# A change to a kernel

A Trainium2 kernel in raw Bass. Each change is traced through the code before it is run; then its result is given, and at the end why.

## The inputs

From the reference program:

~~~python
D_MODEL = 1024
BATCH = 1
SEQ = 128
DEPTH = 2
DEC_BATCH = 1
DEC_SEQ = 512
PAST_LEN = 128
GRID_W = 64
N_MIXERS = 2
N_ATTN_LAYERS = (DEPTH + 1) // 2
N_SSM_LAYERS = DEPTH // 2
N_HEADS = 16
N_KV_HEADS = 4
HEAD_DIM = 64
Q_WIDTH = N_HEADS * HEAD_DIM
KV_WIDTH = N_KV_HEADS * HEAD_DIM
WINDOW = 128
BLOCK = 128
ROPE_BASE = 10000.0
SSM_WIDTH = D_MODEL
SSM_GROUP = 16
N_GROUPS = SSM_WIDTH // SSM_GROUP
STATE = 64
SSM_CHUNK = 128
D_FF = -(-8 * D_MODEL // (3 * 256)) * 256
DN_ALPHA = (2 * DEPTH) ** 0.25
DN_BETA = (8 * DEPTH) ** -0.25
LN_EPS = 1e-5
NEG_INF = -1e30
kernel_name = "hybrid_swa_s5_diffusion_step"
~~~

The reference program's inputs, by name, type and shape:

~~~text
x_prompt: float32 [1, 128, 1024]
x_sample: float32 [1, 512, 1024]
cache_k: float32 [1, 1, 128, 4, 64]
cache_v: float32 [1, 1, 128, 4, 64]
state_ssm_re: float32 [1, 1, 2, 64, 64]
state_ssm_im: float32 [1, 1, 2, 64, 64]
c: float32 [1, 1024]
c_ctx: float32 [1024]
w_ada: float32 [2, 1024, 6144]
b_ada: float32 [2, 6144]
ln_g: float32 [2, 2, 1024]
ln_b: float32 [2, 2, 1024]
w_qkv: float32 [1, 1024, 1536]
w_o: float32 [1, 1024, 1024]
attn_sink: float32 [1, 16]
ssm_w_in: float32 [1, 1024, 1024]
ssm_lam_re: float32 [1, 2, 64, 64]
ssm_lam_im: float32 [1, 2, 64, 64]
ssm_log_dt: float32 [1, 2, 64]
ssm_b_re: float32 [1, 2, 64, 64, 16]
ssm_b_im: float32 [1, 2, 64, 64, 16]
ssm_c_re: float32 [1, 2, 64, 16, 64]
ssm_c_im: float32 [1, 2, 64, 16, 64]
ssm_d: float32 [1, 1024]
ssm_w_glu: float32 [1, 1024, 2048]
ssm_w_out: float32 [1, 1024, 1024]
ffn_w1: float32 [2, 1024, 2816]
ffn_w3: float32 [2, 1024, 2816]
ffn_w2: float32 [2, 2816, 1024]
~~~

## The kernel

This version passes the check below. Parts that the changes do not touch are left out, as marked.

~~~python
from contextlib import ExitStack, nullcontext
import numpy as np
import concourse.bass as bass
from concourse import mybir
ACT = mybir.ActivationFunctionType
ALU = mybir.AluOpType
F32 = mybir.dt.float32
F32R = mybir.dt.float32r
P = 128
D = 1024
KT = D // P
CTX = 128
LAT = 512
TOK = CTX + LAT
HALF = TOK // 2
# ... lines 16 to 18 left out
HD = 64
GROUPS = 64
GCH = 16
STATE = 64
CHUNK = 8
NCHUNK = TOK // CHUNK
CCH = CTX // CHUNK
LCH = LAT // CHUNK
ALPHA = 4.0 ** 0.25
LN_EPS = 1e-5
SCALE = HD ** -0.5
NEG = -1e30
SLOTS = 4
# ... lines 32 to 34 left out
assert sum(_n for _, _n in PHASES) * P == FF
# ... lines 36 to 41 left out
BASE, COUNT = {}, {}
_at = 0
for _name, _n in STAGES:
    BASE[_name], COUNT[_name] = _at, _n
# ... lines 46 to 68 left out
def host_constants():
# ... lines 70 to 81 left out
    for p in range(P):
        axis, half, f = (p % HD) // 32, (p % 32) // 16, p % 16
# ... lines 84 to 88 left out
        self.eng, self.sem, self.n, self.i, self.per = eng, sem, 0, None, 0
# ... lines 90 to 100 left out
def hybrid_step(nc, I, O):
    ctx = ExitStack()
    with ctx:
        def psum(name, shape):
            return ctx.enter_context(nc.psum_tensor(name, shape, F32))
        def sem(name):
            return ctx.enter_context(nc.semaphore(name))
        top = [((nc.sbuf_base + 63) // 64) * 64]
        def place(name, shape, dt=F32, at=None):
            size = int(np.prod(shape[1:])) * 4
            size = (size + 31) // 32 * 32
            where = top[0] if at is None else at
            t = nc.alloc_sbuf_tensor_at(name, shape, dt, offset=where)
            if at is None:
                top[0] += size
            return t, where + size
        def sb(name, shape, dt=F32):
            return place(name, shape, dt)[0]
        X = sb("X", [P, KT, TOK])
# ... lines 120 to 122 left out
        IDENT = sb("IDENT", [P, P])
        MEANW = sb("MEANW", [P, P])
        ONE = sb("ONE", [P, 2])
        PV1 = sb("PV1", [P, P])
        PV2 = sb("PV2", [P, 56])
        MODS = sb("MODS", [P, 2, MODQ, 2])
# ... lines 129 to 134 stand in the diff
        MT = sb("MT", [P, 2, 2, P])
        XH = sb("XH", [P, KT, TOK], F32R)
        xl_at = top[0]
        XL = sb("XL", [P, KT, TOK], F32R)
        AR, AI = sb("AR", [P, 2, GROUPS]), sb("AI", [P, 2, GROUPS])
        H0, FINS = sb("H0", [P, 2, GROUPS]), sb("FINS", [P, 2, GROUPS])
        common_end = top[0]
# ... lines 142 to 144 left out
        HT, ffn_end = place("HT", [P, 2, TOK], at=e)
        ACC, e = place("ACC", [P, TOK], at=ffn_end - 4 * 4 * TOK)
        PIVOT, e = place("PIVOT", [P, TOK], at=e)
        SQA, _e = place("SQA", [P, 3, TOK], at=common_end + 12 * 4 * TOK)
        SQB, _e = place("SQB", [P, 3, TOK], at=xl_at + 4 * 4 * TOK)
        YT, e = place("YT", [P, 2, TOK], at=common_end + 2 * 4 * TOK)
        XM, e = place("XM", [P, 2, TOK], at=e)
        RSTD, e = place("RSTD", [P, TOK], at=e)
        RT, e = place("RT", [P, TOK], at=e)
        STD, ln_end = place("STD", [P, TOK], at=e)
# ... lines 155 to 161 left out
        S, e = place("S", [P, 8, 4 * P], at=e)
        PT, e = place("PT", [P, 4, 4, P], at=e)
        KN, _e = place("KN", [P, 2 * P], at=e - 4 * 2 * P)
# ... lines 165 to 172 left out
        Q1, _e = place("Q1", [P, CHUNK, 4, GCH], at=rows_at)
# ... lines 174 to 176 left out
        CT, e = place("CT", [P, 2, KT, P], at=e)
# ... lines 178 to 206 left out
        UT, _e = place("UT", [P, KT, TOK], at=common_end + 4 * KT * TOK)
# ... lines 208 to 210 left out
        BT, _e = place("BT", [P, 2, 8, 2, P], at=st_end)
# ... lines 212 to 217 left out
        B_SCR = nc.dram_tensor("b_scratch", (ITEMS, P, 8 * P), F32, kind="Internal").ap()
        C_SCR = nc.dram_tensor("c_scratch", (ITEMS, P, 8 * P), F32, kind="Internal").ap()
# ... lines 220 to 226 stand in the diff
        def halves(bank):
            return PS[:, bank:bank + 2, 0:HALF]
        def by_half(ap):
            return ap.rearrange("p (h t) -> p h t", h=2)
# ... lines 231 to 234 left out
        psum_free = sem("psum_free")
        silu_done = sem("silu_done")
        hid_hi = sem("hid_hi")
        hid_lo = sem("hid_lo")
# ... lines 239 to 244 stand in the diff
        attn_in = sem("attn_in")
        memset_done = sem("memset_done")
# ... lines 247 to 258 left out
        x_ready = sem("x_ready")
        xm_ready = sem("xm_ready")
# ... lines 261 to 271 stand in the diff
             "t", "kv", "qrot", "s", "max", "stat", "exp", "p", "tr", "pt", "pv", "oh", "ol")]
        ATTN_DMAS = 5
        (lam_in, ssm_in, ssm_a, ssm_v, ssm_t, bb_ready, g_ready, kern_ps, ks_copied, ks_ready, bp_ready, bt_ps, bt_ready,
# ... lines 275 to 281 left out
        u_out, u_in = [[sem(f"s5_u_{x}{half}") for half in range(2)] for x in ("out", "in")]
# ... lines 283 to 314 left out
        def load_turn(sp, name, i, first=False, after_ada=0):
# ... lines 316 to 328 left out
        def load_ada(sp, first, count, dense=None):
# ... lines 330 to 348 left out
        def split_hi(n, u, ada, first=False):
# ... lines 350 to 353 left out
        def split_lo(n, u):
            nc.vector.wait_ge(hi_ready, n + 1)
            nc.vector.tensor_tensor(WL[:, u], RAW[:, u], WH[:, u].bitcast(F32), ALU.subtract).then_inc(lo_ready, 1)
# ... lines 357 to 369 left out
        norm_after = [BASE["wo"] + 8, BASE["down02"] + 8, BASE["wout"] + 8, BASE["down12"] + 8]
        def pe_stage(pe, name, moving_h, moving_l, kt=KT, ready=None, count=0, paced=False):
            base = BASE[name]
            held = max(kt - 2, 0)
            normed = base + COUNT[name] in norm_after
# ... lines 375 to 381 left out
            def split_panel(n):
                if not isinstance(n, int) or n >= SLOTS:
                    pe.wait_ge(psum_free, n - SLOTS + 1)
                if item_in:
                    item = item_in.pop((n - base) % SLOTS, None)
                    if item is not None:
                        pe.wait_ge(ks_copied, 3 * item + 3)
                        pe.wait_ge(bt_ready, 2 * item + 2)
                pe.wait_ge(hi_ready, n + 1)
                pe.wait_ge(lo_ready, n + 1)
            if paced:
                for u in range(SLOTS):
                    split_panel(base + u)
                for k in range(held):
                    pe.wait_ge(ready, count + k + 1)
# ... lines 397 to 403 stand in the diff
                            pe.wait_ge(ready, count + k + 1)
                        tile(u, k)
                    if u == 0 and (name, 0) in ITEM_AT:
                        pe.wait_ge(psum_free, base)
# ... lines 408 to 414 stand in the diff
                ins.then_inc(pe_done, 1)
            def turn(i):
                for u in range(SLOTS):
                    if normed and u == 2:
                        pe.wait_ge(ln_pivot, norm_after.index(base + 8) + 1)
# ... lines 420 to 426 stand in the diff
                        pe_ssm_start(pe, u)
                    if isinstance(i, int) and u % 2 == 0:
                        pair = 2 * i + u // 2 + 1
                        if pair and (name, pair) in ITEM_AT:
                            pe.wait_ge(psum_free, base + 2 * pair + 2)
# ... lines 432 to 453 left out
        ADA_PARTS = [(0, 0, 2, 3, 0), (0, 2, 6, 7, 0), (1, 0, 2, 7, P), (1, 2, 6, 7, 0)]
# ... lines 455 to 463 left out
        def pool_ada(part):
            g = nc.gpsimd
            layer, first, end, bank, c0 = ADA_PARTS[part]
# ... lines 467 to 475 left out
            for s in range(2):
                for u in range(SLOTS):
                    row = (2 * u + s) * n
# ... lines 479 to 493 left out
        def pe_mods(pe, part):
            layer, first, end, bank, c0 = ADA_PARTS[part]
# ... lines 496 to 508 left out
        def pe_pivot(pe, q):
            pe.wait_ge(ln_sum, 2 * q + 1)
            for h in range(2):
                ins = nc.tensor.matmul(PS[:, 4 + h, 0:HALF], MEANW[:, :], ACC[:, HALF * h:HALF * h + HALF],
                                       start=True, stop=True)
            ins.then_inc(ln_mean, 1)
# ... lines 515 to 530 stand in the diff
        v_link = vchain.link
        def act_gated(name, func):
            base = BASE[name]
            def body(i, last):
                for c in range(2):
                    n = base + SLOTS * i + 2 * c
                    nc.scalar.wait_ge(pe_done, n + 1)
                    nc.scalar.activation(by_half(GT[:, c, :]), halves(4 * c), func).then_inc(silu_done, 1)
# ... lines 539 to 541 left out
                    nc.scalar.wait_ge(psum_free, n + 2)
                    nc.scalar.activation(HH[:, bass.ds(2 * i + c, 1), :].rearrange("p a t -> p (a t)"),
                                         HT[:, c, :], ACT.Copy).then_inc(hid_hi, 1)
# ... lines 545 to 547 left out
        def dve_gated(name, pairs_before):
            base = BASE[name]
# ... lines 550 to 570 left out
        def act_split_only(name):
            base = BASE[name]
# ... lines 573 to 579 left out
        def act_split_norm(name, q):
            a = nc.scalar
            base = BASE[name]
            more = base + COUNT[name] < PANELS
            def split(u):
# ... lines 585 to 591 stand in the diff
                if k >= 3:
                    a.wait_ge(ln_sqsum, 7 * q + k - 2)
                a.activation(squares(q)[:, k % 2 if k else 2, :], X[:, k, :], ACT.Square).then_inc(ln_sq, 1)
            for u in range(SLOTS):
                split_hi(base + u + SLOTS, u, ada=ada_before(name))
            a.wait_ge(memset_done, 3)
# ... lines 598 to 613 stand in the diff
            split(3)
            square(7)
        def stream_parts(permuted):
            if not permuted:
                return [(0, 0, slice(0, CTX), slice(0, CTX)), (1, 0, slice(CTX, HALF), slice(CTX, HALF)),
                        (1, 1, slice(0, HALF), slice(HALF, TOK))]
            return [(s, h, cs, h) for h in range(2) for s, cs in ((0, slice(0, CCH)), (1, slice(CCH, NCHUNK)))]
        def dve_residual(name, layer, gate):
            base = BASE[name]
            v = nc.vector
            def body(i, last):
                for u in range(SLOTS):
# ... lines 626 to 629 left out
                    for s, b, cols, where in stream_parts(layer == 1):
                        if layer == 0:
                            src, dst = PS[:, 2 * u + b, cols], tile[:, where]
                        else:
                            src = PS[:, 2 * u + b, 0:HALF].rearrange("p (t c) -> p t c", c=NCHUNK)[:, :, cols]
                            dst = tile[:, HALF * b:HALF * b + HALF].rearrange("p (t c) -> p t c", c=NCHUNK)[:, :, cols]
# ... lines 636 to 644 left out
        def dve_residual_norm(name, layer, gate, q):
            base = BASE[name]
            v = nc.vector
            more = base + COUNT[name] < PANELS
            def residual(k):
                v.wait_ge(pe_done, base + k + 1)
                col = MODS[:, layer, gate * KT + k, :]
                for s, b, cols, where in stream_parts(layer == 1):
                    if layer == 0:
                        src, dst = PS[:, 2 * (k % SLOTS) + b, cols], X[:, k, where]
                    else:
                        src = PS[:, 2 * (k % SLOTS) + b, 0:HALF].rearrange("p (t c) -> p t c", c=NCHUNK)[:, :, cols]
                        dst = X[:, k, HALF * b:HALF * b + HALF].rearrange("p (t c) -> p t c", c=NCHUNK)[:, :, cols]
                    ins = v.scalar_tensor_tensor(out=dst, in0=src, scalar=col[:, s:s + 1], in1=dst, op0=ALU.mult, op1=ALU.add)
                ins.then_inc(psum_free, 1)
            def add_to_sum(k):
# ... lines 661 to 667 stand in the diff
                v.wait_ge(ln_sqsum, 7 * q + k - 1) if 7 * q + k > 1 else None
                total = squares(q)[:, 2, :]
                v.tensor_tensor(total, total, squares(q)[:, k % 2, :], ALU.add).then_inc(ln_sqsum, 1)
            def split(u):
                if more:
# ... lines 673 to 716 stand in the diff
                for u in range(SLOTS):
                    n = base + SLOTS * i + u
                    nc.vector.wait_ge(pe_done, n + 1)
                    nc.vector.tensor_copy(by_half(dest[:, bass.ds(SLOTS * i + u, 1), :].rearrange("p a t -> p (a t)")),
                                          halves(2 * u)).then_inc(psum_free, 1)
# ... lines 722 to 724 left out
        def dve_mods(part):
            v = nc.vector
            layer, first, end, bank, c0 = ADA_PARTS[part]
# ... lines 728 to 736 left out
            v.tensor_tensor(MODS[:, layer, q], src, bias,
                            ALU.add).then_inc(mods_read, 1)
            v.wait_ge(mods_read, part + 1)
            for sixth in range(first, end):
# ... lines 741 to 743 left out
                if part and sixth % 3 == 1:
# ... lines 745 to 747 left out
                    v_link(v.tensor_tensor(shift, shift, FOLD[:, :, :], ALU.add))
                if sixth % 3 == 2:
                    v_link(v.tensor_scalar(cols, cols, 1.0 / ALPHA, None, ALU.mult))
        def perm_view(tile):
# ... lines 752 to 793 stand in the diff
            parts = []
            for s in range(2):
                if r == 1:
                    cols = slice(0, CTX) if s == 0 else slice(CTX, TOK)
# ... lines 798 to 803 left out
        def dve_normed(q, r, layer, shift):
            v = nc.vector
            def low(k):
                v.wait_ge(xm_ready, KT * r + k + 1)
                v.wait_ge(xh_ready, KT * r + k + 1)
# ... lines 809 to 815 stand in the diff
            scale(0)
            for k in range(KT):
                if k >= 2:
                    v.wait_ge(xl_ready, KT * r + k - 1)
                v.wait_ge(ln_y, KT * q + k + 1)
# ... lines 821 to 826 left out
                    low(0)
                if k < KT - 1:
# ... lines 829 to 834 stand in the diff
            for k in range(KT):
                a.wait_ge(ln_y, KT * q + k + 1)
                sc = MODS[:, layer, (shift + 1) * KT + k, :]
                sh = MODS[:, layer, shift * KT + k, :]
                for s, (src, dst) in enumerate(sections(r, k, XH[:, k, :])):
# ... lines 840 to 845 stand in the diff
                v.wait_ge(xh_ready, KT * r + k + 1)
                v.tensor_tensor(XL[:, k, :], XM[:, k % 2, :], XH[:, k, :].bitcast(F32), ALU.subtract).then_inc(xl_ready, 1)
            for k in range(KT):
# ... lines 849 to 853 left out
                for s in range(2):
                    cols = slice(0, CTX) if s == 0 else slice(CTX, TOK)
                    src, dst = X[:, k, cols], XM[:, k % 2, cols]
# ... lines 857 to 861 left out
        def act_high(r, k):
            a = nc.scalar
            a.wait_ge(xm_ready, KT * r + k + 1)
            a.activation(XH[:, k, :], XM[:, k % 2, :], ACT.Copy).then_inc(xh_ready, 1)
        def dve_norm_modulate(q, r, layer, shift):
            dve_norm(q)
# ... lines 868 to 875 stand in the diff
        HEADS_OF = [(j, h) for j in range(2) for h in range(2)]
# ... lines 877 to 882 left out
        def pe_attention_start(pe):
            pe.wait_ge(psum_free, qkv_end)
            pe.wait_ge(attn_in, 16 * ATTN_DMAS)
            t = lambda bank, col, src: nc.tensor.transpose(PS[:, bank, P * col:P * col + P], src, IDENT[:, :])
            for bank in range(2):
                for b in range(2):
                    for d in range(2):
                        c0 = CTX + P * (2 * bank + b)
# ... lines 891 to 925 left out
        def queries(block, B):
            first = 0 if block is None else block * P + CTX
# ... lines 928 to 1038 left out
        def pe_attention(pe):
            pe.wait_ge(att_kv, 5)
            pe_scores(pe, 0)
            for t, (block, B, pair) in enumerate(STEPS):
# ... lines 1043 to 1058 left out
                for k in range(kt):
                    val = VN[:, 0, :] if block is None else CV[:, :] if k == 0 else VN[:, first_key(block) + k, :]
                    for h in range(2):
                        c0 = P * B + HD * h
# ... lines 1063 to 1068 left out
        def complex_mult(eng, chn, out_re, out_im, ar, ai, br, bi, t1, t2, minus_bi=None):
# ... lines 1070 to 1075 left out
        def pool_ssm_start(g):
# ... lines 1077 to 1084 left out
            for r, nm in enumerate(("re", "im")):
                for d in range(2):
                    rows = slice(STATE * d, STATE * d + STATE)
# ... lines 1088 to 1098 left out
        def act_discretise():
            a = nc.scalar
            a.wait_ge(lam_in, 16 * LAM_DMAS)
            a.activation(LDT[:, :], LDT[:, :], ACT.Exp).then_inc(ssm_a, 1)
            a.wait_ge(ssm_v, 1)
            a.activation(MAG[:, :], ZR[:, :], ACT.Exp).then_inc(ssm_a, 1)
            a.wait_ge(ssm_v, 2)
            a.activation(SINH[:, :], ZI[:, :], ACT.Sin, scale=0.5).then_inc(ssm_a, 1)
            a.activation(SIN[:, :], ZI[:, :], ACT.Sin).then_inc(ssm_a, 1)
        def act_ssm_start(piece):
            a = nc.scalar
            if piece == 0:
                a.wait_ge(ssm_t, 1)
                a.activation(AC[:, :, :], PS[:, 0, 0:6 * GROUPS].rearrange("p (a g) -> p a g", g=GROUPS), ACT.Copy).then_inc(ssm_a, 1)
                return
# ... lines 1114 to 1120 stand in the diff
            a.activation(POWX[0:64, :, 1:10, :], POW[0:64], ACT.Copy).then_inc(ssm_a, 1)
            a.activation(POWX[0:64, :, 0, :], POW[0:64, :, 0, :], ACT.Copy).then_inc(ssm_a, 1)
            a.activation(POWX[64:P, :, 0:9, :], POW[64:P][:, :, ::-1, :], ACT.Copy).then_inc(ssm_a, 1)
            a.activation(POWX[64:P, :, 9, :], POW[64:P, :, 0, :], ACT.Copy).then_inc(ssm_a, 1)
        def dve_discretise():
# ... lines 1126 to 1129 left out
            v.wait_ge(ssm_a, 1)
# ... lines 1131 to 1187 left out
        def pool_inputs(g):
# ... lines 1189 to 1196 left out
            g.tensor_tensor(BB[:, 1], BB[:, 1], BW1[:, :, :], ALU.add).then_inc(bb_ready, 1)
            g.wait_ge(bb_ready, 1)
            g.wait_ge(ssm_a, 13)
            g.wait_ge(ssm_v, 5)
        def pe_ssm_start(pe, u):
            if u == 1:
                pe.wait_ge(psum_free, BASE["wo"] + 5)
                pe.wait_ge(ssm_v, 3)
                for r in range(6):
                    ins = nc.tensor.transpose(PS[:, 0, GROUPS * r:GROUPS * r + GROUPS], GM[:, r].rearrange("g d p -> g (d p)"),
# ... lines 1207 to 1217 stand in the diff
            T, slot, half = b // 2, b % 2, slice(64 * (b % 2), 64 * (b % 2) + 64)
            c = [CT[:, r, T, half].rearrange("p (g n) -> p g n", n=GCH).unsqueeze(1).to_broadcast([P, 10, 4, GCH]) for r in range(2)]
            pw = [POWX[:, r, :, 4 * b:4 * b + 4].unsqueeze(3).to_broadcast([P, 10, 4, GCH]) for r in range(2)]
            out = [G[:, slot, r].rearrange("p g k n -> p k g n") for r in range(2)]
            part = W1[:, :, :, :].rearrange("p g k n -> p k g n")
            if b == 0:
                v.wait_ge(bb_ready, 1)
                v.wait_ge(ssm_a, 13)
# ... lines 1226 to 1445 left out
        def dve_ssm():
# ... lines 1447 to 1456 left out
            def run(trips, first, n, count0):
                with loop(v, trips) as i:
                    for u in range(UN):
                        c = count0 + 4 * UN * i + 4 * u
                        s = first + UN * i + u
                        if n == 2:
                            last = both[:, :, bass.ds(s - 1, 1), :].rearrange("p a s (r g) -> p (a s) r g", r=2)
                            now = both[:, :, bass.ds(s, 1), :].rearrange("p a s (r g) -> p (a s) r g", r=2)
                        else:
                            last, now = ST[:, bass.ds(s - 1, 1)], ST[:, bass.ds(s, 1)]
# ... lines 1467 to 1471 left out
                        v.tensor_tensor(t2[:, :, ::-1, :], last, ai, ALU.mult).then_inc(scan_t, 1)
                        v.wait_ge(scan_t, c + 1)
                        v.tensor_tensor(now, now, t1, ALU.add).then_inc(scan_t, 1)
                        v.wait_ge(scan_t, c + 3)
                        v.tensor_tensor(now, now, t2, ALU.add).then_inc(scan_t, 1)
# ... lines 1477 to 1481 left out
            v.tensor_copy(FINS[:, :, :], ST[:, CCH, :, :]).then_inc(scan_done, 1)
# ... lines 1483 to 1485 left out
            for m in range(KT):
                v.wait_ge(gelu_hi, m + 1)
# ... lines 1488 to 1516 stand in the diff
            rows = [(0, 0, I["b_ada"].rearrange("l (q p) -> (l q) p", p=P)),
                    (0, 96, I["ln_g"].rearrange("l i (k p) -> (l i k) p", p=P)),
                    (1, 0, I["ln_b"].rearrange("l i (k p) -> (l i k) p", p=P)),
                    (1, 32, I["c_ctx"].rearrange("(k p) -> k p", p=P)),
# ... lines 1521 to 1524 left out
            sp.dma_start(IDENT[:, :], I["k_ident"]).then_inc(const_in, 16)
# ... lines 1526 to 1533 left out
            for name, _n in STAGES[2:]:
                if name == "glu":
                    load_turn(sp, name, 0)
                    load_ada(sp, ADA_SECOND, ADA - ADA_SECOND, dense=ADA_THIRD_AT)
                    load_outputs_matrices(sp)
                    for i in range(1, COUNT[name] // SLOTS):
# ... lines 1540 to 1552 stand in the diff
            for b in range(5):
                src = I["x_prompt"][0] if b == 0 else I["x_sample"][0][P * (b - 1):P * b, :]
                a.dma_start(XN[:, b, :], src).then_inc(x_in, 16)
            a.dma_start(MASK[:, :], I["k_masks"]).then_inc(attn_in, 16)
            a.dma_start(ROPE[:, 0, :], I["k_rope"][0]).then_inc(attn_in, 16)
            a.dma_start(ROPE[:, 1, :], I["k_rope"][1]).then_inc(attn_in, 16)
            a.dma_start(CK[:, :], I["cache_k"][0, 0].rearrange("s h d -> s (h d)")).then_inc(attn_in, 16)
            a.dma_start(CV[:, :], I["cache_v"][0, 0].rearrange("s h d -> s (h d)")).then_inc(attn_in, 16)
            a.dma_start(SINK[:, :], I["attn_sink"][0:1, :].to_broadcast([P, HEADS])).then_inc(sink_in, 16)
            a.wait_ge(sv_t, 1)
            a.activation(PV1[:, :], PS[:, 0, 0:P], ACT.Copy).then_inc(pv_ready, 1)
            a.activation(PV2[:, :], PS[:, 1, 0:56], ACT.Copy).then_inc(pv_ready, 1)
# ... lines 1565 to 1596 left out
                if ph < 2:
                    act_split_only(f"down1{ph}")
# ... lines 1599 to 1607 stand in the diff
            nc.vector.memset(ONE[:, :], 1.0).then_inc(memset_done, 1)
            nc.vector.memset(SC[:, :, :], 0.0).then_inc(memset_done, 1)
            v.wait_ge(const_in, 16)
            v.tensor_reduce(SUMS[:, :], IDENT[:, :].rearrange("p (u s) -> p s u", u=SLOTS)[:, 0:GCH, :],
                            mybir.AxisListType.X, ALU.add).then_inc(sums_ready, 1)
# ... lines 1613 to 1646 left out
                if ph < 2:
                    dve_residual(f"down1{ph}", 1, 5)
# ... lines 1649 to 1658 stand in the diff
            g.wait_ge(att_kv, 4)
            g.dma_start(O["new_k"][0, 0].rearrange("s h d -> s (h d)"), KN[:, :]).then_inc(kv_out, 16)
            g.dma_start(O["new_v"][0, 0].rearrange("s h d -> s (h d)"), VN[:, 0, :]).then_inc(kv_out, 16)
# ... lines 1662 to 1664 left out
            pool_inputs(g)
            for b in range(ITEMS):
# ... lines 1667 to 1672 stand in the diff
            pe.wait_ge(const_in, 16)
            nc.tensor.transpose(PS[:, 0, 0:P], SV[:, 0, :], IDENT[:, :])
            nc.tensor.transpose(PS[:, 1, 0:56], SV[0:56, 1, :], IDENT[0:56, 0:56]).then_inc(sv_t, 1)
# ... lines 1676 to 1697 left out
            pe.wait_ge(ssm_a, 9)
            pe_ffn(pe, 0, 1)
            pe_norm(pe, 1)
            pe_stage(pe, "win", XH, XL, ready=xl_ready, count=2 * KT, paced=True)
            pe_ssm(pe)
            pe_stage(pe, "glu", XH, XL, ready=gelu_lo, paced=True)
# ... lines 1704 to 1711 stand in the diff
    import concourse.bacc as bacc
    from concourse.bass_utils import run_bass_kernel_spmd
# ... lines 1714 to 1722 left out
~~~

## The check

Each version is built for the chip and then run in the instruction-level simulator with its race detector on. The run must end, and the outputs must be finite and agree with the reference within bounds. A version can fail by a data race, a semaphore race, a deadlock, NaN or inf, wrong values, a read of memory that it has not written, or a refusal by the build. The simulator fills memory that was never written with NaN and refuses most reads of bytes that still belong to an earlier tile.

## Change 1, to the kernel above

~~~diff
--- before.py
+++ after.py
@@ -129,6 +129,7 @@
         SC = sb("SC", [P, KT, QUAD])
         SUMS = sb("SUMS", [P, GCH])
         FOLD = sb("FOLD", [P, KT, 2])
+        NS = sb("NS", [P, 6, 5])
         rows_at = top[0]
         ROWS = sb("ROWS", [P, SLOTS * P])
         mt_at = top[0]
@@ -220,7 +221,9 @@
         M_SCR = nc.dram_tensor("m_scratch", (2, 2, SLOTS, MODQ * P), F32, kind="Internal").ap()
         K_SCR = nc.dram_tensor("k_scratch", (GROUPS, 2 * GCH, 15 * GCH), F32, kind="Internal").ap()
         U_SCR = nc.dram_tensor("u_scratch", (D, TOK), F32, kind="Internal").ap()
-        OUTN, _e = place("OUTN", [P, 2, D], at=common_end)
+        GAIN, e = place("GAIN", [P, D], at=ffn_end)
+        OFFSET, e = place("OFFSET", [P, D], at=e)
+        OUTN, e = place("OUTN", [P, 5, D], at=e)
         assert e <= nc.sbuf_usable_end, (e, nc.sbuf_usable_end)
         PS = psum("PS", [P, 8, 512])
         PSF = PS[:, :, :].rearrange("p b n -> p (b n)")
@@ -239,6 +242,7 @@
         dve_chain = sem("dve_chain")
         pool_chain = sem("pool_chain")
         sink_in = sem("sink_in")
+        gains_in = sem("gains_in")
         small_in = sem("small_in")
         const_in = sem("const_in")
         x_in = sem("x_in")
@@ -261,11 +265,12 @@
         xh_ready = sem("xh_ready")
         xl_ready = sem("xl_ready")
         ln_sum, ln_mean, ln_cent = sem("ln_sum"), sem("ln_mean"), sem("ln_cent")
-        ln_pivot, ln_msq, ln_m, ln_off, ln_var = sem("ln_pivot"), sem("ln_msq"), sem("ln_m"), sem("ln_off"), sem("ln_var")
+        ln_pivot, ln_s, ln_rs, ln_wide = sem("ln_pivot"), sem("ln_s"), sem("ln_rs"), sem("ln_wide")
+        ln_m, ln_off, ln_var = sem("ln_m"), sem("ln_off"), sem("ln_var")
         ln_sq, ln_sqsum, ln_ms, ln_std = sem("ln_sq"), sem("ln_sqsum"), sem("ln_ms"), sem("ln_std")
         ln_y, ln_x = sem("ln_y"), sem("ln_x")
         out_t, out_a, out_v = sem("out_t"), sem("out_a"), sem("out_v")
-        out_dma = [sem(f"out_dma{u}") for u in range(2)]
+        out_dma = sem("out_dma")
         kv_out = sem("kv_out")
         (att_t, att_kv, att_qrot, att_s, att_max, att_stat, att_exp, att_p, att_tr, att_pt,
          att_pv, att_oh, att_ol) = [sem("att_" + x) for x in (
@@ -397,7 +402,7 @@
                     for u in range(SLOTS):
                         tile(u, k)
             else:
-                for u in range(SLOTS):
+                for u in range(2):
                     split_panel(base + u)
                     for k in range(held):
                         if u == 0:
@@ -408,7 +413,10 @@
                         pe_item(pe, ITEM_AT[name, 0], 4)
                         item_in[2] = item_in[3] = ITEM_AT[name, 0]
             for u in range(SLOTS):
-                for k in range(held, kt):
+                whole = u >= 2 and not paced
+                if whole:
+                    split_panel(base + u)
+                for k in range(0 if whole else held, kt):
                     if u == 0:
                         pe.wait_ge(ready, count + k + 1)
                     ins = tile(u, k)
@@ -420,7 +428,7 @@
                     split_panel(base + SLOTS * (i + 1) + u)
                     for k in range(kt):
                         ins = tile(u, k)
-                        if normed and u == 1 and k == 1:
+                        if normed and u == 0 and k == kt // 2:
                             pe_pivot(pe, norm_after.index(base + 8))
                     ins.then_inc(pe_done, 1)
                     if isinstance(i, int) and name == "wo" and u < 3:
@@ -515,16 +523,24 @@
         def pe_norm(pe, q):
             if q == 0:
                 pe.wait_ge(ssm_a, 7)
+            bank = 0 if q < 3 else 6
             pe.wait_ge(ln_sum, 2 * q + 2)
-            for h in range(2):
-                ins = nc.tensor.matmul(PS[:, h, 0:HALF], MEANW[:, :], ACC[:, HALF * h:HALF * h + HALF],
-                                       start=True, stop=True)
+            for b in range(5):
+                ins = nc.tensor.matmul(PS[:, bank, b:b + 1], ACC[:, P * b:P * b + P], MEANW[:, 0:1], start=True, stop=True)
             ins.then_inc(ln_mean, 1)
             pe.wait_ge(ln_sqsum, 7 * q + 7)
-            for h in range(2):
-                ins = nc.tensor.matmul(PS[:, 2 + h, 0:HALF], MEANW[:, :], squares(q)[:, 2, HALF * h:HALF * h + HALF],
-                                       start=True, stop=True)
+            for b in range(5):
+                ins = nc.tensor.matmul(PS[:, bank + 1, b:b + 1], squares(q)[:, 2, P * b:P * b + P], MEANW[:, 0:1], start=True, stop=True)
             ins.then_inc(ln_ms, 1)
+            if q == 3:
+                return
+            for row, at, ready in ((0, 1024, ln_s), (3, 2048, ln_rs)):
+                pe.wait_ge(ready, q + 1)
+                for b in range(5):
+                    ins = nc.tensor.matmul(PSF[:, at + P * b:at + P * b + P], NS[:, row, b:b + 1].to_broadcast([P, P]), IDENT[:, :],
+                                           start=True, stop=True)
+                ins.then_inc(ln_wide, 1)
+            pe.wait_ge(ln_m, 2 * q + 2)
         def squares(q):
             return SQB if q else SQA
         vchain = Chain(nc.vector, dve_chain)
@@ -585,7 +601,7 @@
                 if more:
                     split_hi(base + SLOTS + u + SLOTS, u, ada=ada_before(name))
             def square(k):
-                if k < 5:
+                if k < 4:
                     a.wait_ge(ln_cent, KT * q + k + 1)
                 else:
                     a.wait_ge(psum_free, base + k + 1)
@@ -598,16 +614,16 @@
             a.activation(ONE[:, 1:2], ONE[:, 0:1], ACT.Sqrt)
             if q == 0:
                 a.wait_ge(kv_out, 32)
-            split(0)
             for k in range(3):
                 square(k)
+            split(0)
+            square(3)
+            square(4)
             split(1)
-            for k in range(3, 5):
-                square(k)
-            split(2)
             square(5)
             if q == 0:
                 act_ssm_start(0)
+            split(2)
             square(6)
             if q == 0:
                 act_ssm_start(1)
@@ -661,7 +677,7 @@
                 v.wait_ge(psum_free, base + k + 1)
                 return v.tensor_tensor(ACC[:, :], ACC[:, :], X[:, k, :], ALU.add)
             def center(k):
-                v.wait_ge(psum_free, base + min(k, 4) + 1)
+                v.wait_ge(psum_free, base + min(k, 3) + 1)
                 v.tensor_tensor(X[:, k, :], X[:, k, :], PIVOT[:, :], ALU.subtract).then_inc(ln_cent, 1)
             def add_square(k):
                 v.wait_ge(ln_sq, KT * q + k + 1)
@@ -673,44 +689,45 @@
                     split_lo(base + SLOTS + u + SLOTS, u)
             for k in range(SLOTS):
                 residual(k)
-                if k == 1:
+                if k == 0:
                     v.wait_ge(psum_free, base + 1)
                     v_link(v.tensor_copy(ACC[:, :], X[:, 0, :]))
-                if k > 1:
-                    v_link(add_to_sum(k - 1))
-                if k == 3:
-                    add_to_sum(3).then_inc(ln_sum, 1)
+                elif k < 3:
+                    v_link(add_to_sum(k))
+                else:
+                    add_to_sum(k).then_inc(ln_sum, 1)
                 split_lo(base + k + SLOTS, k)
-            residual(4)
-            split(0)
             v.wait_ge(ln_mean, 2 * q + 1)
             v.tensor_scalar(by_half(PIVOT[:, :]), halves(4), 2.0, None, ALU.mult).then_inc(ln_pivot, 1)
             v.wait_ge(ln_pivot, q + 1)
+            for k in range(5):
+                center(k)
             v_link(v.scalar_tensor_tensor(out=ACC[:, :], in0=PIVOT[:, :], scalar=-4.0, in1=ACC[:, :], op0=ALU.mult, op1=ALU.add))
-            for k in range(6):
-                center(k)
+            v.wait_ge(ln_cent, KT * q + 5)
+            residual(4)
+            v_link(add_to_sum(4))
+            split(0)
+            center(5)
+            add_square(1)
+            add_square(2)
             v.wait_ge(ln_cent, KT * q + 6)
             residual(5)
-            v_link(add_to_sum(4))
             v_link(add_to_sum(5))
             split(1)
             center(6)
-            add_square(1)
-            add_square(2)
+            add_square(3)
+            add_square(4)
             v.wait_ge(ln_cent, KT * q + 7)
             residual(6)
             v_link(add_to_sum(6))
-            split(2)
             center(7)
-            add_square(3)
-            add_square(4)
             add_square(5)
+            add_square(6)
             v.wait_ge(ln_cent, KT * q + 8)
             residual(7)
             add_to_sum(7).then_inc(ln_sum, 1)
-            add_square(6)
             add_square(7)
-            split(3)
+            split(2)
         def dve_store(name, dest):
             base = BASE[name]
             def body(i, last):
@@ -752,42 +769,54 @@
             return tile.rearrange("p (t c) -> p t c", c=NCHUNK)
         def dve_norm(q):
             v = nc.vector
+            bank = 0 if q < 3 else 6
+            s = lambda i: NS[:, i, :]
+            v.wait_ge(ln_mean, 2 * q + 2)
+            v.tensor_copy(s(0), PS[:, bank, 0:5]).then_inc(ln_s, 1)
+            v.wait_ge(ln_s, q + 1)
+            v_link(v.tensor_tensor(s(1), s(0), s(0), ALU.mult))
             v.wait_ge(ln_ms, q + 1)
-            v.wait_ge(ln_msq, q + 1)
-            v.scalar_tensor_tensor(out=by_half(RT[:, :]), in0=halves(2), scalar=LN_EPS / ALPHA ** 2,
-                                   in1=by_half(STD[:, :]), op0=ALU.add, op1=ALU.subtract).then_inc(ln_var, 1)
-            v.wait_ge(ln_m, q + 1)
-            for k in range(2):
-                dve_norm_center(q, k)
+            v.scalar_tensor_tensor(out=s(2), in0=PS[:, bank + 1, 0:5], scalar=LN_EPS / ALPHA ** 2, in1=s(1),
+                                   op0=ALU.add, op1=ALU.subtract).then_inc(ln_var, 1)
+            if q < 3:
+                v.wait_ge(ln_wide, 2 * q + 1)
+                dve_norm_center(q, 0, PSF[:, 1024:1024 + TOK])
             v.wait_ge(ln_std, q + 1)
-            v_link(v.reciprocal(RSTD[:, :], STD[:, :]))
-            v_link(v.tensor_tensor(RT[:, :], RT[:, :], RSTD[:, :], ALU.mult))
-            v_link(v.tensor_tensor(RT[:, :], RT[:, :], RSTD[:, :], ALU.mult))
-            v_link(v.scalar_tensor_tensor(out=RSTD[:, :], in0=RT[:, :], scalar=3.0, in1=RSTD[:, :], op0=ALU.subtract, op1=ALU.mult))
-        def dve_norm_center(q, k):
-            nc.vector.tensor_tensor(X[:, k, :], X[:, k, :], ACC[:, :], ALU.subtract).then_inc(ln_off, 1)
+            v_link(v.reciprocal(s(3), s(4)))
+            v_link(v.tensor_tensor(s(5), s(2), s(3), ALU.mult))
+            v_link(v.tensor_tensor(s(5), s(5), s(3), ALU.mult))
+            v.scalar_tensor_tensor(out=s(3), in0=s(5), scalar=3.0, in1=s(3), op0=ALU.subtract, op1=ALU.mult).then_inc(ln_rs, 1)
+            if q < 3:
+                dve_norm_center(q, 1, PSF[:, 1024:1024 + TOK])
+        def dve_norm_center(q, k, mean):
+            nc.vector.tensor_tensor(X[:, k, :], X[:, k, :], mean, ALU.subtract).then_inc(ln_off, 1)
         def dve_norm_scale(q, k):
             v = nc.vector
             if k >= 2:
                 v.wait_ge(ln_x, KT * q + k - 1)
             v.wait_ge(ln_off, KT * q + k + 1)
+            if k == 0:
+                v.wait_ge(ln_wide, 2 * q + 2)
+            else:
+                v.wait_ge(ln_m, 2 * q + 2)
             v.scalar_tensor_tensor(out=YT[:, k % 2, :], in0=X[:, k, :], scalar=PV1[:, 2 * MODQ + KT * q + k:2 * MODQ + KT * q + k + 1],
-                                   in1=RSTD[:, :], op0=ALU.mult, op1=ALU.mult).then_inc(ln_y, 1)
+                                   in1=RSTD[:, :] if k else PSF[:, 2048:2048 + TOK], op0=ALU.mult, op1=ALU.mult).then_inc(ln_y, 1)
         def act_norm(q):
             a = nc.scalar
-            a.wait_ge(ln_mean, 2 * q + 2)
-            a.activation(by_half(STD[:, :]), halves(0), ACT.Square).then_inc(ln_msq, 1)
-            a.activation(by_half(ACC[:, :]), halves(0), ACT.Copy).then_inc(ln_m, 1)
             a.wait_ge(ln_var, q + 1)
-            a.activation(STD[:, :], RT[:, :], ACT.Sqrt).then_inc(ln_std, 1)
+            a.activation(NS[:, 4, :], NS[:, 2, :], ACT.Sqrt).then_inc(ln_std, 1)
+            if q == 3:
+                return
+            a.wait_ge(ln_wide, 2 * q + 1)
+            a.activation(ACC[:, :], PSF[:, 1024:1024 + TOK], ACT.Copy).then_inc(ln_m, 1)
+            a.wait_ge(ln_wide, 2 * q + 2)
+            a.activation(RSTD[:, :], PSF[:, 2048:2048 + TOK], ACT.Copy).then_inc(ln_m, 1)
         def act_norm_shift(q, k):
             a = nc.scalar
             a.wait_ge(ln_y, KT * q + k + 1)
             src, dst = YT[:, k % 2, :], X[:, k, :]
             if q == 1:
                 src, dst = src.rearrange("p (c t) -> p t c", t=CHUNK), perm_view(dst)
-            if q == 3:
-                src, dst = perm_view(src), dst.rearrange("p (c t) -> p t c", t=CHUNK)
             a.activation(dst, src, ACT.Identity, bias=PV2[:, KT * q + k:KT * q + k + 1]).then_inc(ln_x, 1)
         def sections(r, k, dest):
             y = YT[:, k % 2, :]
@@ -809,7 +838,8 @@
                 v.tensor_tensor(XL[:, k, :], XM[:, k % 2, :], XH[:, k, :].bitcast(F32), ALU.subtract).then_inc(xl_ready, 1)
             def scale(k):
                 if k >= 2:
-                    dve_norm_center(q, k)
+                    v.wait_ge(ln_m, 2 * q + 1)
+                    dve_norm_center(q, k, ACC[:, :])
                     v.wait_ge(xh_ready, KT * r + k - 1)
                     v.wait_ge(xm_ready, KT * r + k - 1)
                 dve_norm_scale(q, k)
@@ -829,6 +859,8 @@
                     scale(k + 1)
                 if k:
                     low(k)
+                if k == 0:
+                    split_lo(norm_after[q] + 3, 3)
             v.wait_ge(ln_x, KT * q + KT)
         def act_normed(q, r, layer, shift):
             a = nc.scalar
@@ -840,6 +872,8 @@
                     ins = a.activation(dst, src, ACT.Identity, bias=sh[:, s:s + 1], scale=sc[:, s:s + 1])
                 ins.then_inc(xh_ready, 1)
                 act_norm_shift(q, k)
+                if q == 0 and k == 0:
+                    act_ssm_start(2)
         def dve_modulate(r, layer, shift, before):
             v = nc.vector
             def low(k):
@@ -868,8 +902,6 @@
             dve_normed(q, r, layer, shift)
         def act_norm_modulate(q, r, layer, shift):
             act_norm(q)
-            if q == 0:
-                act_ssm_start(2)
             act_normed(q, r, layer, shift)
         qkv_end = BASE["wo"]
         STEPS = [(block, B, pair) for block in (None, 0, 1, 2, 3) for B in range(2) for pair in range(2)]
@@ -1114,7 +1146,7 @@
             for n in range(2 * piece - 2, 2 * piece):
                 a.wait_ge(ssm_t, 2 + n)
                 a.activation(CT[:, n // 2, 4 * (n % 2):4 * (n % 2) + 4, :].rearrange("p a n -> p (a n)"),
-                             PS[:, 2 + n, :], ACT.Copy).then_inc(ssm_a, 1)
+                             PS[:, 2 + n if piece == 1 else 4 + n, :], ACT.Copy).then_inc(ssm_a, 1)
         def act_powers():
             a = nc.scalar
             a.wait_ge(ssm_v, 4)
@@ -1207,11 +1239,12 @@
                                               IDENT[0:GROUPS, 0:GROUPS])
                 ins.then_inc(ssm_t, 1)
             if u >= 2:
-                pe.wait_ge(psum_free, BASE["wo"] + 4 + u)
+                pe.wait_ge(psum_free, BASE["wo"] + (8 if u == 3 else 4 + u))
+                first = 6 if u == 3 else 2
                 pe.wait_ge(ssm_in, 16 * SSM_DMAS)
                 for n in range(2):
                     for T in range(4):
-                        ins = nc.tensor.transpose(PS[:, 2 * u - 2 + n, P * T:P * T + P], CT[:, u - 2, 4 * n + T, :], IDENT[:, :])
+                        ins = nc.tensor.transpose(PS[:, first + n, P * T:P * T + P], CT[:, u - 2, 4 * n + T, :], IDENT[:, :])
                     ins.then_inc(ssm_t, 1)
         def dve_kernels(b):
             v = nc.vector
@@ -1488,29 +1521,54 @@
                 v.tensor_tensor(XL[:, m, :], YIN[:, m, :], XH[:, m, :].bitcast(F32), ALU.subtract).then_inc(gelu_lo, 1)
         def XBANK(k):
             return 4 + 2 * (k % 2)
-        def act_out(a):
+        def dve_out(v):
+            v.wait_ge(ln_rs, 4)
+            v.wait_ge(gains_in, 32)
+            v_link(v.tensor_scalar(NS[:, 3, :], NS[:, 3, :], -0.5, None, ALU.mult))
             for b in range(5):
-                a.wait_ge(out_t, 2 * b + 1)
-                if b >= 2:
-                    a.wait_ge(out_dma[b % 2], 16 * (b // 2))
-                a.activation(OUTN[:, b % 2, 0:512], PS[:, 2 * (b % 4), :], ACT.Copy).then_inc(out_a, 1)
-        def dve_out(v):
+                v.wait_ge(out_t, b + 1)
+                at = 1024 * (b % 4)
+                v.scalar_tensor_tensor(out=OUTN[:, b, :], in0=PSF[:, at:at + D], scalar=NS[:, 0, b:b + 1], in1=GAIN[:, :],
+                                       op0=ALU.subtract, op1=ALU.mult).then_inc(out_a, 1)
+                v.wait_ge(out_a, b + 1)
+                v.scalar_tensor_tensor(out=OUTN[:, b, :], in0=OUTN[:, b, :], scalar=NS[:, 3, b:b + 1], in1=OFFSET[:, :],
+                                       op0=ALU.mult, op1=ALU.add).then_inc(out_v, 1)
+        def out_pieces(b):
+            pieces, i = [], P * b
+            while i < P * b + P:
+                t, c = divmod(i, NCHUNK)
+                stop = min(P * b + P, i - c + (CCH if c < CCH else NCHUNK))
+                dst, c0 = (O["y_prompt"], c) if c < CCH else (O["y_sample"], c - CCH)
+                pieces.append((slice(i - P * b, stop - P * b),
+                               dst[0].rearrange("(c t) n -> t c n", t=CHUNK)[t, c0:c0 + stop - i, :]))
+                i = stop
+            return pieces
+        def store_tokens(eng, half):
             for b in range(5):
-                v.wait_ge(out_t, 2 * b + 2)
-                if b >= 2:
-                    v.wait_ge(out_dma[b % 2], 16 * (b // 2))
-                nc.vector.tensor_copy(OUTN[:, b % 2, 512:1024], PS[:, 2 * (b % 4) + 1, :]).then_inc(out_v, 1)
-        def pe_out(pe, q):
-            pe.wait_ge(ln_x, KT * q + KT)
-            for b in range(5):
-                if b >= 4:
-                    pe.wait_ge(out_a, b - 3)
-                    pe.wait_ge(out_v, b - 3)
-                for k in range(KT):
-                    ins = nc.tensor.transpose(PS[:, 2 * (b % 4) + k // 4, P * (k % 4):P * (k % 4) + P],
-                                              X[:, k, P * b:P * b + P], IDENT[:, :])
-                    if k % 4 == 3:
-                        ins.then_inc(out_t, 1)
+                eng.wait_ge(out_v, b + 1)
+                for rows, dst in out_pieces(b)[half::2]:
+                    eng.dma_start(dst, OUTN[rows, b, :]).then_inc(out_dma, 16)
+        def pe_out(pe):
+            def turn_tokens(k, b):
+                return nc.tensor.transpose(PS[:, 2 * (b % 4) + k // 4, P * (k % 4):P * (k % 4) + P],
+                                           X[:, k, P * b:P * b + P], IDENT[:, :])
+            pe.wait_ge(psum_free, norm_after[3] - 1)
+            pe.wait_ge(ln_cent, 4 * KT)
+            for k in range(KT - 1):
+                for b in range(3):
+                    turn_tokens(k, b)
+            pe.wait_ge(psum_free, norm_after[3])
+            for b in range(3):
+                turn_tokens(KT - 1, b).then_inc(out_t, 1)
+            pe_norm(pe, 3)
+            pe.wait_ge(ln_var, 4)
+            for k in range(KT):
+                ins = turn_tokens(k, 3)
+            ins.then_inc(out_t, 1)
+            pe.wait_ge(out_a, 1)
+            for k in range(KT):
+                ins = turn_tokens(k, 4)
+            ins.then_inc(out_t, 1)
         block = ctx.enter_context(nc.Block())
         @block.sync
         def _(sp):
@@ -1540,13 +1598,8 @@
                         load_turn(sp, name, i, after_ada=ADA if i == 1 else 0)
                 else:
                     load_stage(sp, name)
-            for b in range(5):
-                sp.wait_ge(out_a, b + 1)
-                sp.wait_ge(out_v, b + 1)
-                dst = O["y_prompt"][0] if b == 0 else O["y_sample"][0][P * (b - 1):P * b, :]
-                sp.dma_start(dst, OUTN[:, b % 2, :]).then_inc(out_dma[b % 2], 16)
-            sp.wait_ge(out_dma[0], 48)
-            sp.wait_ge(out_dma[1], 32)
+            store_tokens(sp, 0)
+            sp.wait_ge(out_dma, 16 * sum(len(out_pieces(b)) for b in range(5)))
             sp.wait_ge(kv_out, 32)
         @block.scalar
         def _(a):
@@ -1599,9 +1652,7 @@
             act_split_norm("down12", 3)
             last = 3
             act_norm(last)
-            for k in range(KT):
-                act_norm_shift(last, k)
-            act_out(a)
+            store_tokens(a, 1)
         @block.vector
         def _(v):
             nc.vector.memset(MEANW[:, :], 1.0 / D).then_inc(memset_done, 1)
@@ -1649,10 +1700,6 @@
             dve_residual_norm("down12", 1, 5, 3)
             last = 3
             dve_norm(last)
-            for k in range(KT):
-                if k >= 2:
-                    dve_norm_center(last, k)
-                dve_norm_scale(last, k)
             dve_out(v)
         @block.gpsimd
         def _(g):
@@ -1667,6 +1714,9 @@
                 pool_powers(g, b)
             pool_ssm(g)
             g.wait_ge(fin_out, 32)
+            g.wait_ge(psum_free, BASE["wout"] + 8)
+            g.dma_start(GAIN[:, :], I["ln_g"].rearrange("l i n -> (l i) n")[3:4, :].to_broadcast([P, D])).then_inc(gains_in, 16)
+            g.dma_start(OFFSET[:, :], I["ln_b"].rearrange("l i n -> (l i) n")[3:4, :].to_broadcast([P, D])).then_inc(gains_in, 16)
         @block.tensor
         def _(pe):
             pe.wait_ge(small_in, 96)
@@ -1704,8 +1754,7 @@
             pe_stage(pe, "wout", HH, HL, ready=hid_lo, count=PAIRS_BEFORE["glu"])
             pe_norm(pe, 2)
             pe_ffn(pe, 1, 3)
-            pe_norm(pe, 3)
-            pe_out(pe, 3)
+            pe_out(pe)
 OUTPUTS = {"y_prompt": (1, CTX, D), "y_sample": (1, LAT, D), "new_k": (1, 1, CTX, KV_HEADS, HD),
            "new_v": (1, 1, CTX, KV_HEADS, HD), "new_re": (1, 1, 2, GROUPS, STATE), "new_im": (1, 1, 2, GROUPS, STATE)}
 def kernel(**inputs):
~~~

### Trace

1. The hunks in order.
- `NS` [P,6,5] is added (120 bytes, padded to 128).
- `GAIN`, `OFFSET` and a five-slot `OUTN` are placed from `ffn_end`.
- Semaphores: `gains_in`, `ln_s`, `ln_rs` and `ln_wide` are new, `ln_msq` is gone, and `out_dma` becomes one semaphore.
- `pe_stage`, where not paced: only panels 0 and 1 are started early; panels 2 and 3 run whole.
- The pivot moves to u 0, `k == kt // 2`.
- `pe_norm` makes per-token columns in two banks, then broadcasts them into PSF 1024.. and 2048...
- The ACT and DVE residual-norm orders change.
- `dve_norm`, `act_norm`, scale and center use NS, PSF, ACC and RSTD.
- `split_lo` of slot 3 and `act_ssm_start(2)` move into the normed loops.
- The third SSM transpose moves to banks 6 and 7.
- Output is transposed before normalisation, and `out_pieces` stores it from SP and ACT.

2. Space. `OUTN` ends at `ffn_end` + 4096 + 4096 + 20480 = `ffn_end` + 28672 bytes. The full total cannot be formed, since several allocations are left out. The printed large ones (X, XH, XL, small tables) leave no visible overflow.

3. Pivot. `pe_pivot` writes banks 4 and 5 in the middle of panel 4, which accumulates in banks 0 and 1. Could panel 2's result still be there? `ln_sum` 2q+1 comes from `add_to_sum(3)`, after `residual(3)`, so panel 2 is read. Panel 6 waits `ln_pivot`. The sum of four tiles times 2/1024 is their mean, and `-4.0` recentres ACC. Each later tile is centred before its residual, with `ln_cent` waited. Closed.

4. ACT/DVE cycle in the residual norm? ACT squares 0 to 2 need `ln_cent` 8q+1..3, which DVE issues before `split(0)`. ACT `split(0)` follows, and DVE `split(0)` can pass. Square 3 needs `ln_sqsum` 7q+1, from `add_square(1)`; square 4 needs `psum_free` base+5 and `ln_sqsum` 7q+2. DVE `split(1)` comes after both adds and `residual(5)`, which needs only panel 5. Square 5 needs add 3, square 6 needs add 4, and square 7 needs `residual(7)` and add 5. DVE reaches each of these first. Closed.

5. SSM pieces. u=2 writes banks 2 and 3 and raises `ssm_t` to 3; piece 1 reads banks 2 and 3. u=3 waits `psum_free` wo+8, writes banks 6 and 7, and piece 2 reads `4 + n` = 6, 7. `ssm_a` counts 4 + 1 + 2 = 7 before `pe_norm(0)`, then 9 before `pe_ffn`. The call of u=3 is in a left-out line; neither side of `pe_norm(0)` conflicts, because that uses banks 0 to 5 for q 0.

6. Stats. `ACC[:, 128b..]` is stationary and `MEANW[:, 0:1]` moving, so the output is [128 tokens, 1]. Each column is its own single-matmul group. The Trainium skill says `first_mm` clears bits, not data, so columns 0 to 3 survive column 4. Means sit in bank 0 and squares in bank 1, so DVE's read of bank 0 does not meet PE's write of bank 1.

7. Broadcast. The stationary is `NS[:, row, b:b+1].to_broadcast([P, P])` against IDENT, so out[m,n] = NS[n,row,b]. The pieces at 1024+128b lie in bank 2 (b 0..3) and bank 3 (b 4); those at 2048+128b lie in banks 4 and 5. No piece crosses a bank. The row values exist: `ln_s` marks row 0, and `ln_rs` marks row 3 after Newton.

8. NS chain. s(1) follows `wait_ge(ln_s, q + 1)`; s(2) has one PSUM input; ACT reads it on `ln_var` and writes s(4); `ln_std` guards the reciprocal. The last formula gives -2/std, hence the -0.5 in `dve_out`.

9. Is PSF overwritten before DVE reads it? `pe_norm` waits `ln_m`, which covers ACT's two copies. DVE's center 0, center 1 and scale 0 also read. The next stage's first tile waits `xl_ready`, which needs `xh_ready`, which needs `ln_y` of scale 0. Both centers precede scale 0 on the same DVE queue, which the Trainium skill calls strict FIFO. In the paced stage bank 2 is written after `xl_ready` +1, with the same chain. Closed.

10. ACT and DVE both read banks 2 and 3 after `ln_wide` 2q+1: `dve_norm_center(q, 0, PSF...)` and `a.activation(ACC[:, :], PSF...)`. After 2q+2, ACT's RSTD copy and DVE's scale 0 can likewise meet on banks 4 and 5. Does any line order them? None does. They are reads of stable data, so no value depends on the order and no data race in the ordinary sense exists. The Trainium skill, however, counts read against read in one bank and quadrant as a collision on the chip. Whether the simulator's detector applies that to two reads is not printed. This stays the main doubt.

11. ACC and RSTD. ACT overwrites ACC after `ln_wide`, which follows PE's mean matmuls; the Trainium skill says matmuls complete in program order. DVE centers k ≥ 2 wait `ln_m` 2q+1, and scales k ≥ 1 wait 2q+2. Center 0 and 1 plus six more give `ln_off` 8 per norm.

12. Splits. `split_lo(norm_after[q] + 3, 3)` is the panel `split(3)` would have had. DVE reaches it in the k 0 trip without needing PE beyond `pe_norm`. A paced PE stage waits all four `lo_ready` first, and DVE does not wait on that stage before posting it. Whole panels 2 and 3 call `split_panel` just before their tiles, so item waits are kept.

13. Output PE. `psum_free` norm_after[3]-1 frees banks 0 to 5, and `ln_cent` 32 makes X[0..6] final. Tile 7 waits the last residual. `pe_norm(3)` uses banks 6 and 7, then returns. Token block 3 goes into banks 6 and 7 after `ln_var` 4, which follows both reads. Block 4 goes into banks 0 and 1 after `out_a` 1. `out_t` counts 1 to 5 and matches `b + 1`. Each block is 1024 contiguous floats in PSF.

14. `dve_out`. (x - mean)·gain, then times rstd plus offset; token is the partition, so the [P,1] scalars fit. The second operation waits `out_a`. GAIN and OFFSET are row 3 of the flattened (l i) tables, waited by `gains_in` 32. Their DMAs wait `psum_free` wout+8 and `fin_out`, after the SSM work that printed lines place there; HH, HL, GT and HT end at `ffn_end`.

15. `out_pieces`. Position i is t·80 + c. Block 0 gives rows 0-16 prompt t 0, 16-80 sample, 80-96 prompt t 1, 96-128 sample c 0..31. Block 3 starts at 384 = 4·80+64 and cuts at 400, 416, 480, 496. Block 4 cuts at 560 and 576. The counts are 4, 4, 3, 5, 3 = 19, and SP waits 304. The single wait is the full total, so mixed queues cannot satisfy it early. No two pieces share a destination row. The removed permutation in `act_norm_shift` is replaced by this indexing.

16. Weighing. Slots, counts and token order agree on the printed lines, and no cycle was found. The riskiest new access is DVE's PSF read beside PE's next stage, closed by `pe.wait_ge(ready, count + k + 1)`. The unordered ACT and DVE reads of step 10 could be reported as a bank conflict; they cannot change a value in a simulator that treats reads as harmless. The forecast is a pass, with a bank conflict as the chief alternative.

Verdict before the run: it passes the check (chance of passing: 62 in 100).

### Result

The version failed with a data race.

~~~text
PsumBankConflict: PSUM bank conflict (core 0): Activation READ(PS) and the earlier DVE READ(PS) both use PSUM bank 2, partitions 0-31, and nothing orders them: the earlier instruction is DVE instruction #555 and engine Activation is only synchronized with DVE instructions through #554.
Prior Instruction I-3928 : DVE TensorTensor wait:S[ln_wide]>=1 out=[dt.float32@X_49_set:[[5120, 128], [1, 640]]] in=[dt.float32@X_49_set:[[5120, 128], [1, 640]], dt.float32@PS_set+1024:[[4096, 128], [1, 640]]] op=AluOpType.subtract  update:S[ln_off]++1
Current Instruction I-1728 : ACT Activation wait:S[ln_wide]>=1 out=[dt.float32@ACC_75_set:[[640, 128], [1, 640]]] in=[dt.float32@PS_set+1024:[[4096, 128], [1, 640]], 0, 1, 0] func=ActivationFunctionType.Copy  update:S[ln_m]++1
~~~

## Trying a fix

Step 10 found this fault: Activation's ACC copy and DVE #555 `dve_norm_center(q, 0, ...)` both read bank 2 after `ln_wide` 1, and Activation is synchronized only through #554. This repair orders ACT behind center 1 as well, and orders the `RSTD` copy behind scale 0 in banks 4 and 5.

~~~diff
--- before.py
+++ after.py
@@ -809,6 +809,8 @@
                 return
             a.wait_ge(ln_wide, 2 * q + 1)
+            a.wait_ge(ln_off, KT * q + 2)
             a.activation(ACC[:, :], PSF[:, 1024:1024 + TOK], ACT.Copy).then_inc(ln_m, 1)
             a.wait_ge(ln_wide, 2 * q + 2)
+            a.wait_ge(ln_y, KT * q + 1)
             a.activation(RSTD[:, :], PSF[:, 2048:2048 + TOK], ACT.Copy).then_inc(ln_m, 1)
         def act_norm_shift(q, k):
~~~

`ln_off` 8q+2 covers both PSF centers, and `ln_y` 8q+1 covers scale 0. None of the three needs `ln_m`, so no cycle arises. Center 2 waits `ln_m` 2q+1 and scale 1 waits 2q+2, so later increments follow the new waits. PE's `ln_m` wait now covers the DVE reads too. No space changes. The remaining risk is a later fault in the SSM pieces, the output transposes or left-out callers. Chance of passing: 77 in 100.

The patched version passed the check.

The pass confirms that ordering ACT behind the DVE reads removes the reported conflict; the patched version was not run on a chip. The two waits cure the fault. They give up an overlap: the `ACC` copy now also waits for center 1, which follows the `ln_rs` increment. The centers could instead read `ACC` after `ln_m`, as in the kernel before the change. No run tested either wait alone.

## Why change 1 failed

The deciding rule is in the message and in the Trainium skill's PSUM page: two engines on one bank and quadrant conflict, reads included. In `act_norm` and `dve_norm` before the change, ACT alone read banks 0 and 1, DVE read banks 2 and 3 with `halves(2)`, and DVE's centers and first scale read SBUF.

A run of the failing version on a chip would likely return wrong values if the reads overlap: that page measures ScalarE-read with VectorE-read raising `PSUM_COLLISION` and mostly returning wrong data.

The trace in hindsight. Step 10 found the exact pair and answered correctly, "None does", to whether a line orders it. It kept the pair as its main doubt, yet discounted it because "no value depends on the order", and step 16 leaned on "a simulator that treats reads as harmless". No printed text supports that assumption. The page that step 10 itself cites counts read against read as a collision. That rule, with the two equal `ln_wide` waits, pointed to a failure before the run, although the check's printed list does not name a bank conflict.

Step 10's second pair, the `RSTD` copy against scale 0 in banks 4 and 5, was unordered too, and the patched version orders it. Step 10 missed a third pair: `dve_norm_center(q, 1, ...)` also read banks 2 and 3 with no wait against ACT's `ACC` copy. The patched version's wait for `ln_off` KT*q+2 covers it.

Step 14 overreached in placing the ends of HH, HL and GT: only `HT` is printed as ending at `ffn_end`. Step 11's count of eight `ln_off` increments per norm holds for q 0 to 2 only: at q 3 no center is called in the norm. The recounts of 28672 bytes, 19 pieces and 304 hold.

To carry over. When two different engines access the same PSUM bank and quadrant, require waits that order one access after the other, whichever semaphores they wait on. Two reads of stable data still conflict.
